# A change to a kernel

A Trainium2 kernel in raw Bass. Each change is traced through the code before it is run; then its result is given, and at the end why.

## The inputs

From the reference program:

~~~python
D_MODEL = 1024
BATCH = 1
SEQ = 256
DEPTH = 2
D_CONV = D_MODEL
CONV_GROUPS = 8
SHORT_CONV_K = 3
D_RNN = D_MODEL
RNN_HEADS = 4
RNN_HEAD_DIM = D_RNN // RNN_HEADS
RNN_CONV_K = 4
LRU_C = 8.0
N_BRANCH = 2
D_FF = 2816
D_IN = 3 * D_CONV + 2 * D_RNN + N_BRANCH * D_MODEL
SPLITS = (D_CONV, 2 * D_CONV, 3 * D_CONV, 3 * D_CONV + D_RNN, 3 * D_CONV + 2 * D_RNN)
ALPHA = (2.0 * DEPTH) ** 0.25
BETA = (8.0 * DEPTH) ** -0.25
LN_EPS = 1e-5
DEPTH_2 = 1
CHUNK = 64
QBLK = 128
EPS = 1e-6
REC_HEADS = 4
REC_DK = 128
REC_DV = 128
REC_W = REC_HEADS * REC_DV
ATT_HEADS = 8
ATT_DH = 64
ATT_W = ATT_HEADS * ATT_DH
IDX_HEADS = 8
IDX_DIM = 64
TOPK_MAX = 256
NUM_BUCKETS = 32
MAX_DISTANCE = 128
N_GROUPS = 4
EXPERTS_PER_GROUP = 4
N_EXPERTS = N_GROUPS * EXPERTS_PER_GROUP
TOP_K_EXPERTS = 2
D_EXPERT = 512
MIX_W = REC_W + ATT_W
D_IN_2 = int(sum(IN_SIZES))
IN_OFFSETS = tuple(int(o) for o in np.cumsum(IN_SIZES)[:-1])
_drawn_inputs = setup_inputs
def setup_inputs(seed=0):
    out = dict(first_inputs(seed))
    for name, value in second_inputs(seed + 1).items():
        if name != "x":
            out[name + "_2"] = value
    return out
def setup_inputs(seed=0):
    import zlib
    import numpy as np
    out = dict(_drawn_inputs(seed))
    spreads = {}
    factors = {'b_merge': 2.964,
     'rg_b': 6.037,
     'norm1_g_2': 3.137,
     'norm2_g_2': 8.0,
     'lb_logits_2': 8.0,
     'rec_out_g_2': 8.0,
     'q_norm_g_2': 8.0,
     'k_norm_g_2': 8.0,
     'idx_k_norm_g_2': 3.952,
     'idx_k_norm_b_2': 4.735,
     'attn_out_g_2': 8.0,
     'b_rg_2': 8.0,
     'b_re_2': 42.444}
    for name, (base, spread) in spreads.items():
        noise = np.random.default_rng([zlib.crc32(name.encode()), seed]).standard_normal(out[name].shape)
        drawn = base * np.exp(spread * noise) if base else spread * noise
        out[name] = __import__('jax').numpy.asarray(drawn.astype(out[name].dtype))
    for name, factor in factors.items():
        out[name] = (out[name] * factor).astype(out[name].dtype)
    return out
~~~

## The kernel

This version passes the check below. Parts that the changes do not touch are left out, as marked.

~~~python
from contextlib import ExitStack
import numpy as np
import concourse.bass as bass
from concourse import mybir
F32 = mybir.dt.float32
F32R = mybir.dt.float32r
U8 = mybir.dt.uint8
U32 = mybir.dt.uint32
I32 = mybir.dt.int32
ALU = mybir.AluOpType
ACT = mybir.ActivationFunctionType
AX_X = mybir.AxisListType.X
AX_XY = mybir.AxisListType.XY
P = 128
T = 256
TT = T // P
D = 1024
KD = D // P
DEPTH = 2
# ... lines 20 to 25 left out
RING = 3
UNIT = 2048
# ... lines 28 to 33 left out
UNITS_LAYER = OFF_FFN2 + UNITS_FFN
# ... lines 35 to 37 left out
EXPERTS = 16
OFF_WOUT2 = 16
UNITS_2 = 20
UNITS = DEPTH * UNITS_LAYER + UNITS_2
SLOTS = 128
# ... lines 43 to 49 stand in the diff
FAR = BLOCKS - 2
FAR_SLOT = FAR * SLOTS
FAR_BANKS = [5, 6, 7, 0]
NORM_FILL, MERGE_FILL, H1_FILL = 20, 18, 10
V_SC, V_RC, V_RCB, V_BM, V_RGB, V_A, NVEC = 0, 3, 7, 8, 10, 12, 13
# ... lines 55 to 71 left out
def constants():
    rel = np.arange(HANK) - 255
    far = np.maximum(np.abs(rel), 1).astype(np.float32)
    large = 8 + (np.log(far / np.float32(8)) / np.float32(np.log(16)) * np.float32(8)).astype(np.int32)
    bucket = np.where(rel > 0, 16, 0) + np.where(np.abs(rel) < 8, np.abs(rel), np.minimum(large, 15))
    onehot = (bucket[None, :] == np.arange(32)[:, None]).astype(np.float32)
    s, t = np.arange(P)[:, None], np.arange(P)[None, :]
    masks = [s == t] + [(s // (2 * h) == t // (2 * h)) & (s % (2 * h) < h) & (t % (2 * h) >= h)
# ... lines 80 to 88 stand in the diff
    return w[row:row + 256].reshape(2, P, D).transpose(1, 0, 2).reshape(P, UNIT)
def swiglu_units(steps):
    steps = list(steps)
    order = list(steps[0][:2])
    for before, (g, u, _) in zip(steps, steps[1:]):
        order += [g, u, before[2]]
    return order + [steps[-1][2]]
def weight_stream(a):
# ... lines 97 to 115 left out
    experts = [u for e in range(EXPERTS) for u in (*tall(w1[e]), *tall(w3[e]), rows(w2[e], 0), rows(w2[e], 256))]
    ada = a["w_ada_2"][0].reshape(DEPTH, KD // DEPTH, P, ADA_PIECES, 512).transpose(0, 3, 2, 1, 4)
    return np.stack(units), np.stack(experts), ada.reshape(DEPTH * ADA_PIECES, P, UNIT)
def expert_unit(b, j):
    if j < 4:
        return j + (6 * b - 2 if b else 0)
    return 6 * b + (4 + j if b < BLOCKS - 1 else j)
# ... lines 123 to 126 left out
def build(nc, t, out):
    ctx = ExitStack()
    with ctx:
        def sb(name, shape, dt=F32, scope=ctx):
            return scope.enter_context(nc.sbuf_tensor(name, shape, dt))
        def sem(name):
            return ctx.enter_context(nc.semaphore(name))
        raw = sb("raw", [P, RING, UNIT])
# ... lines 135 to 137 left out
        xT = sb("xT", [P, KD, 2, T], F32R)
        xThi, xTlo = (xT[:, :, part, :] for part in range(2))
        lnrow = sb("lnrow", [P, 2, D])
        mod = sb("mod", [P, 6 * D])
        eye = sb("eye", [P, P])
        zero_w = sb("zero_w", [P, P], F32R)
        ones = sb("ones", [P, P])
# ... lines 145 to 163 left out
        def bank(b, a=0, e=512):
            return ps[:, b * 512 + a:b * 512 + e]
# ... lines 166 to 244 left out
        route = ExitStack()
# ... lines 246 to 249 left out
        rlogT = sb("rlogT", [20, T], F32, route)
        rbias = sb("rbias", [P, 20], F32, route)
        rlog = sb("rlog", [P, TT, 20], F32, route)
        rt = sb("rt", [P, TT, 64], F32, route)
        falling = sb("falling", [P, 4], F32, route)
# ... lines 255 to 269 stand in the diff
        wlo3 = sb("wlo3", [P, UNIT], F32R, moe)
        raw5 = sb("raw5", [P, UNIT], F32, moe)
        tests = sb("tests", [P, 2, BATCH], F32, moe)
        far = sb("far", [P, TT, 2], F32, moe)
        share = sb("share", [P, 2, TT, SLOTS], F32, moe)
        oneh = sb("oneh", [P, 2, TT, BATCH], F32R, moe)
# ... lines 276 to 282 stand in the diff
        chosen = gated.rearrange("p (i s) -> p i s", i=TT)
        chosen2 = hide.rearrange("p (i s) -> p i s", i=TT)
# ... lines 285 to 290 stand in the diff
        loaded = [sem(f"loaded{s}") for s in range(RING)]
        hi_done = sem("hi_done")
        lo_done = sem("lo_done")
        used = sem("used")
# ... lines 295 to 313 left out
        xT_ps = sem("xT_ps")
        xThi_done = sem("xThi_done")
        xTlo_done = sem("xTlo_done")
# ... lines 317 to 339 left out
        ev = {name: sem(name) for name in (
# ... lines 341 to 343 left out
            "evac lvl_ready lvl_ps rec_in recv_ps rec_sq rec_ss rec_std "
            "ik_ps ik_mv ik_std ik_norm ikT_ps ikT qk_ss qk_std qk_norm qkT_ps qkT "
# ... lines 346 to 352 stand in the diff
        stored = [sem("stored0"), sem("stored1")]
        back = [sem("back0"), sem("back1")]
        BASE = ROUND_2
        N_H1, N_CAT, N_H2 = 3 * DEPTH, 3 * DEPTH + 1, 3 * DEPTH + 2
        EVAC_HOLD = 4
# ... lines 358 to 364 left out
        AV_BANK = [6, 0]
        FFN_DONE = DEPTH * 2 * FFN_STEPS
        XT_DONE = 4 * (N_H2 + 1)
        def expert_used(n):
            return used, UNITS + n
        def expert_hi_done(p):
            return hi_done, UNITS + p + 1
# ... lines 372 to 376 left out
        def unit_split(eng, p):
            eng.wait_ge(lo_done, RING + UNITS + p + 1)
# ... lines 379 to 388 left out
        CAT_TURNS = [(0, 0, 6), (0, 1, 7), (1, 0, 2), (1, 1, 3)]
        def logits(i):
            return lnrow[:, 1, :].rearrange("p (h s) -> p h s", s=P) if i == 0 else lg[:, :, :]
        def sp_block2(sp):
            for p in range(6 * BLOCKS):
                b, j = UNIT_OF[p]
                if p < RING:
                    sp.wait_ge(lo_done, UNITS - (UNITS - 1 - p) % RING + RING)
# ... lines 397 to 413 stand in the diff
                    cs = slice(512 * half, 512 * half + 512)
                    sp.wait_ge(ev["final"], 2 * half + i + 1)
                    sp.dma_start(out[0, i * P:(i + 1) * P, cs], x[:, i, cs]).then_inc(out_done, 16)
            sp.wait_ge(out_done, 16 * 2 * TT)
        def pool_block2(pool):
            pool.wait_ge(rows_free, 3 * DEPTH + 1)
            pool.dma_start(lnrow[:, 0, :], t["norm1_g_2"].partition_broadcast(P)).then_inc(ev["gain1_in"], 16)
# ... lines 421 to 427 left out
            for dst, src in loads:
                pool.dma_start(dst, src).then_inc(ev["block2_in"], 16)
            pool.wait_ge(ev["h1_free"], 1)
            pool.dma_start(lnrow[:, 0, :], t["norm2_g_2"].partition_broadcast(P)).then_inc(ev["gain2_in"], 16)
# ... lines 432 to 442 left out
            pool.dma_start(rw[:, :, 4:20], t["w_re_2"].rearrange("o (k p) n -> p (o k) n", p=P)).then_inc(ev["router_in"], 16)
            pool.dma_start(rbias[:, 0:4], t["b_rg_2"].partition_broadcast(P)).then_inc(ev["router_in"], 16)
# ... lines 445 to 465 stand in the diff
                pool.dma_start(t["yd"][b * SLOTS:(b + 1) * SLOTS, :], ybuf[:, b % 2, :]).then_inc(stored[b % 2], 16)
            g.memset(tests[0:1, :, :], 0.0)
            pool.drain()
# ... lines 469 to 482 stand in the diff
            for i in range(TT):
                for j in range(2):
                    pool.indirect_dma_start(raw[:, i, j * D:(j + 1) * D], None, t["yd"][0:FAR_SLOT + 1, :],
                                            bass.IndirectOffsetOnAxis(slot_i[:, i, j:j + 1], 0)).then_inc(back[i], 16)
        def pe_block2(pe, cols_unit, tokens_unit, rows_unit, transpose_x, keep_busy):
            mm = nc.tensor.matmul
            def mod_sums(r, b):
# ... lines 490 to 492 left out
                last.then_inc(ev[f"mod{r}_ps"], 1)
# ... lines 494 to 503 left out
            pe.wait_ge(xTlo_done, 4 * N_H1 + 4)
# ... lines 505 to 579 left out
            def turn_cat(j):
                half, i, b = CAT_TURNS[j]
# ... lines 582 to 614 left out
            pe.wait_ge(xTlo_done, 4 * N_CAT + 2)
# ... lines 616 to 625 left out
            weigh(1, range(4, 8)).then_inc(ev["av1_ps"], 1)
# ... lines 627 to 631 left out
            pe.wait_ge(xTlo_done, 4 * N_CAT + 4)
# ... lines 633 to 635 left out
            pe.wait_ge(xTlo_done, 4 * N_H2 + 4)
            pe.wait_ge(ev["rw_split"], 1)
            for k in range(KD):
                for j, (w, xp) in enumerate(((rwhi, xThi), (rwhi, xTlo), (rwlo, xThi))):
                    last = mm(ps[0:20, 4 * 512:4 * 512 + T], w[:, k, :], xp[:, k, :], start=k == 0 and j == 0,
                              stop=k == KD - 1 and j == 2)
            last.then_inc(ev["routeT_ps"], 1)
            pe.wait_ge(ev["routeT"], 1)
            for i in range(TT):
# ... lines 645 to 651 stand in the diff
            mm(bank(6, 16, 32), ones[:, :], both[:, 0, :], start=False, stop=True)
# ... lines 653 to 665 stand in the diff
                    pe.wait_ge(xTlo_done if (q - 3) % 2 else xThi_done, XT_DONE + (q - 3) // 2 + 1)
# ... lines 667 to 684 stand in the diff
                    last = mm(o, lo, wh[:, rs], start=False, stop=k == KD - 1)
                last.then_inc(used, 1)
# ... lines 687 to 693 left out
            def outputs(b, j):
# ... lines 695 to 710 left out
                last.then_inc(used, 1)
# ... lines 712 to 718 left out
            def far_products(b):
                n = b - FAR
                for half in range(2):
                    pe.wait_ge(ev["y_right"], FAR + 2 + (1 + half if n else 0))
                    for i in range(TT):
                        ins = mm(bank(FAR_BANKS[2 * half + i]), share[:, n, i, :], ybuf[:, b % 2, 512 * half:512 * half + 512],
                                 start=n == 0, stop=n == 1)
                        if n == 1:
                            ins.then_inc(ev["far_ps"], 1)
# ... lines 728 to 740 stand in the diff
                    if b == BLOCKS - 1:
                        turn_shares()
# ... lines 743 to 754 stand in the diff
            pe.wait_ge(ev["shareT"], 1)
            far_products(FAR)
            far_products(FAR + 1)
        def act_block2(act, turn, split_xT, silu, hid_hi):
            act_fn = nc.scalar.activation
            def rms_root(name):
                act.wait_ge(ev[f"ss{name}"], 1)
                act_fn(std[:, :, 0], var[:, :, 0], ACT.Sqrt).then_inc(ev[f"std{name}"], 1)
            def modulation(r, b):
                act.wait_ge(ev[f"mod{r}_ps"], 1)
                act_fn(mod[:, 2048 * r:2048 * r + 2048], banks(b, 4), ACT.Copy).then_inc(ev[f"mod{r}"], 1)
# ... lines 766 to 774 left out
            for u in range(16):
                turn(BASE, u)
                src = halves(u % EVAC_HOLD)
# ... lines 778 to 833 left out
            def cat_hi(j):
                half, i, b = CAT_TURNS[j]
                act.wait_ge(xT_ps, 4 * N_CAT + j + 1)
                act_fn(xThi[:, 4 * half:4 * half + 4, i * P:(i + 1) * P], turned(b), ACT.Copy).then_inc(xThi_done, 1)
# ... lines 838 to 852 left out
            act_fn(pT[:, 0:1].rearrange("p k h t -> p (k h t)"), prob_banks(0), ACT.Copy).then_inc(ev["pT0"], 1)
# ... lines 854 to 858 left out
            act_fn(pT[:, 0, 4:8].rearrange("p h t -> p (h t)"), bank(1), ACT.Copy).then_inc(ev["pT1_b"], 1)
            act.wait_ge(ev["att_ss"], 1)
            act_fn(nrm[:, 1, 16:24], nrm[:, 0, 16:24], ACT.Sqrt, bias=eps[:, 1:2]).then_inc(ev["att_std"], 1)
            act.wait_ge(ev["av1_ps"], 1)
# ... lines 863 to 866 left out
            cat_hi(2)
            cat_hi(3)
# ... lines 869 to 876 stand in the diff
                elif p >= SPLITS:
# ... lines 878 to 889 stand in the diff
            act_fn(rt[:, :, 32:33], rt[:, :, 32:33], ACT.Exp).then_inc(ev["rexp2"], 1)
            act_fn(spare[:, :], eps[:, 0:1], ACT.Silu)
            def freed(b, j):
                p = expert_unit(b, j) + SPLITS
# ... lines 894 to 917 stand in the diff
                        act_fn(share[:, :, :, :].rearrange("p n i s -> p (n i s)"), bank(5), ACT.Copy).then_inc(ev["shareT"], 1)
                if b >= 1:
                    act.wait_ge(ev["hT_ps"], b)
                    if b >= 2:
# ... lines 922 to 933 stand in the diff
                    for i in range(TT):
                        act.wait_ge(back[i], 32)
                        act_fn(raw[:, 2, i * D:(i + 1) * D], raw[:, i, 0:D], ACT.Identity,
                               scale=rt[:, i, 33:34]).then_inc(ev["first_w"], 1)
                if 1 <= b < BLOCKS:
                    freed(b - 1, 4)
                    act.wait_ge(*expert_used(expert_unit(b - 1, 5) + 1))
                    if b >= 3:
                        act.wait_ge(stored[(b - 1) % 2], stored_to(b - 3))
                    act_fn(ybuf[:, (b - 1) % 2, 0:512], bank(3), ACT.Copy).then_inc(ev["y_left"], 1)
                    freed(b - 1, 5)
        def dve_block2(dve, pieces, turn, split_xT, hid_lo, refine):
# ... lines 946 to 993 left out
            def select(n):
                b = 4 + 2 * (n % 2)
                v.copy_predicated(amat[:, :, :], levels[:, n:n + 1, :].to_broadcast([P, 2 * HEADS, P]),
                                  banks(b, 2).rearrange("p (m t) -> p m t", t=P))
# ... lines 998 to 1012 left out
            for u in range(16):
# ... lines 1014 to 1065 left out
                elif u == 14:
# ... lines 1067 to 1070 left out
                    for i in range(TT):
                        for half in range(2):
                            part = qkf[:, 16 * i + 8 * half:16 * i + 8 * half + 8, :]
# ... lines 1074 to 1110 left out
            def cat_lo(j):
                half, i, b = CAT_TURNS[j]
# ... lines 1113 to 1154 left out
            def att_norm(i):
# ... lines 1156 to 1166 left out
                weighed = (araw[:, :], bank(AV_BANK[1]))[i]
# ... lines 1168 to 1207 left out
            def expert_lo(p):
                if p >= SPLITS:
                    dve.wait_ge(*expert_used(p - SPLITS + 1))
                dve.wait_ge(*expert_hi_done(p))
                v.tensor_tensor(splits[p % SPLITS][1], raws[p % RAWS], splits[p % SPLITS][0].bitcast(F32),
                                ALU.subtract).then_inc(lo_done, 1)
# ... lines 1214 to 1231 left out
            v.tensor_tensor(R(8, 12), rlog[:, :, 0:4], four(R(0, 1)), ALU.subtract).then_inc(ev["rexp_in"], 1)
# ... lines 1233 to 1246 left out
            v.tensor_tensor(R(32, 33), R(2, 3), R(1, 2), ALU.subtract).then_inc(ev["rexp2_in"], 1)
            first(R(20, 24), 2, 28)
            def product_of(dst, which):
                v.tensor_tensor(dst.rearrange("p i (g j) -> p i g j", j=4), R(16, 20).unsqueeze(3).to_broadcast([P, TT, 4, 4]),
                                R(which, which + 4).unsqueeze(2).to_broadcast([P, TT, 4, 4]), ALU.mult)
            product_of(pick[:, 0], 24)
            product_of(pick[:, 1], 28)
            dve.drain()
# ... lines 1255 to 1319 stand in the diff
            dve.drain()
            v.reciprocal(R(3, 4), R(3, 4))
            v.reciprocal(R(33, 34), R(33, 34))
            dve.drain()
            v.tensor_tensor(R(34, 35), R(32, 33), R(33, 34), ALU.mult)
# ... lines 1325 to 1331 stand in the diff
                    v.tensor_scalar(other[:, i, :], iota[:, :], far[:, i, 1:2], rt[:, i, 34:35], ALU.is_equal, ALU.mult)
                dve.drain()
                for i in range(TT):
                    ins = v.tensor_tensor(tests[:, i, :], tests[:, i, :], other[:, i, :], ALU.add)
                ins.then_inc(ev["shares_in"], 1)
            def near_sum(i, half):
# ... lines 1338 to 1343 left out
                if half == 0:
                    v.tensor_tensor(acc, acc, row(mod, 5)[:, cs], ALU.mult)
# ... lines 1346 to 1356 stand in the diff
                    dve.wait_ge(hhi_done, FFN_DONE + b)
                    v.tensor_tensor(hTlo[:, :, :].rearrange("p f s -> p (f s)"), bank(2),
# ... lines 1359 to 1366 stand in the diff
                    if b >= 1:
# ... lines 1368 to 1375 stand in the diff
                                    ALU.mult).then_inc(ev["y_right"], 1)
                    near_sum(0, 0)
                    near_sum(0, 1)
                    near_sum(1, 1)
                if b >= 1:
                    freed(b - 1, 4)
                    dve.wait_ge(*expert_used(expert_unit(b - 1, 5) + 1))
                    if b >= 3:
                        dve.wait_ge(stored[(b - 1) % 2], stored_to(b - 3))
                    if b == BLOCKS:
                        v.tensor_tensor(ybuf[:, (b - 1) % 2, 0:512], bank(3), row(mod, 5)[:, 0:512], ALU.mult).then_inc(
                            ev["y_right"], 1)
                    v.tensor_tensor(ybuf[:, (b - 1) % 2, 512:], bank(4), row(mod, 5)[:, 512:], ALU.mult).then_inc(ev["y_right"], 1)
# ... lines 1389 to 1402 left out
        block = ctx.enter_context(nc.Block())
# ... lines 1404 to 1406 left out
        def _(sp):
            def load(rnd, slot):
                sp.wait_ge(lo_done, unit_no(rnd, slot) + 1)
                sp.dma_start(raw[:, slot, :], t["stream"][bass.ds(unit_no(rnd, slot), 1), :, :].rearrange(
                    "o p n -> p (o n)")).then_inc(loaded[slot], 16)
            sp.dma_start(eye[:, :], t["c_eye"]).then_inc(eye_in, 16)
            sp.dma_start(x[:, :, :], t["x"].rearrange("o (i p) d -> p (o i) d", p=P)).then_inc(x_in, 16)
# ... lines 1414 to 1420 left out
        def _(pool):
            for l in range(DEPTH):
                for v, name, n in ((V_SC, "sc_w", 3), (V_RC, "rc_w", 4), (V_RCB, "rc_b", 1), (V_BM, "b_merge", 2),
                                   (V_RGB, "rg_b", 2), (V_A, "a_param", 1)):
                    src = t[name][l:l + 1]
                    src = src.rearrange("o g (k c) -> (o g k) c", c=P) if len(src.shape) == 3 \
# ... lines 1427 to 1451 left out
        def _(pe):
# ... lines 1453 to 1530 left out
            def tokens_unit(rnd, slot, xh, xl, b):
                weights_ready(rnd, slot)
                for i in range(TT):
                    o = bank(b, i * T, (i + 1) * T)
                    for k in range(KD):
                        wh, wl = whi[:, slot, k * 256:(k + 1) * 256], wlo[:, slot, k * 256:(k + 1) * 256]
                        h, lo = xh[:, k, i * P:(i + 1) * P], xl[:, k, i * P:(i + 1) * P]
# ... lines 1538 to 1541 left out
            def rows_unit(rnd, slot, hh, hl, start, stop):
                weights_ready(rnd, slot)
                for i in range(TT):
                    for k in range(2):
                        h, lo = hh[:, k, i * P:(i + 1) * P], hl[:, k, i * P:(i + 1) * P]
# ... lines 1547 to 1558 left out
            def last_rows(units, parts, before, third_first):
                def part(j, bank_no):
# ... lines 1561 to 1565 left out
                    for k in range(2):
                        h, lo = hh[:, k, i * P:(i + 1) * P], hl[:, k, i * P:(i + 1) * P]
# ... lines 1568 to 1686 left out
        def _(act):
# ... lines 1688 to 1695 left out
            def split_xT(n):
                for i in range(TT):
                    for b in range(2):
                        act.wait_ge(xT_ps, n * 4 + (2 * i + b + 1))
                        ks = slice(4 * b, 4 * b + 4)
                        act_fn(xThi[:, ks, i * P:(i + 1) * P], xT_banks(i)[:, ks, :], ACT.Copy).then_inc(xThi_done, 1)
# ... lines 1702 to 1706 left out
            def rest_of(u, base, o):
                act.wait_ge(used, unit_no(*at(base, o)) + 1)
                src = banks(2 * u, 2).rearrange("p (c part t) -> p c part t", part=2, t=T)[:, :, 1, :]
# ... lines 1710 to 1744 left out
            for l in range(DEPTH):
# ... lines 1746 to 1750 left out
                with act.Fori(0, 2) as hf:
# ... lines 1752 to 1755 left out
                    for u, (name, a) in enumerate(HALF):
# ... lines 1757 to 1776 left out
                        src, free = proj(name, a)
# ... lines 1778 to 1823 left out
        def _(dve):
# ... lines 1825 to 1842 left out
            def split_xT(n):
                for i in range(TT):
                    for b in range(2):
                        dve.wait_ge(xThi_done, n * 4 + (2 * i + b + 1))
                        ks, sl = slice(4 * b, 4 * b + 4), slice(i * P, (i + 1) * P)
                        v.tensor_tensor(xTlo[:, ks, sl], xT_banks(i)[:, ks, :], xThi[:, ks, sl].bitcast(F32),
                                        ALU.subtract).then_inc(xTlo_done, 1)
# ... lines 1850 to 1932 left out
            def ada_piece(l, piece, parity, before):
                dve.drain()
                dve.wait_ge(ada_in[parity], l * (16 * ADA_PIECES // 2) + before * 16 + 16)
                part = mod[:, bass.ds(piece * 512, 512)]
# ... lines 1937 to 2168 left out
~~~

## The check

Each version is built for the chip and then run in the instruction-level simulator with its race detector on. The run must end, and the outputs must be finite and agree with the reference within bounds. A version can fail by a data race, a semaphore race, a deadlock, NaN or inf, wrong values, a read of memory that it has not written, or a refusal by the build. The simulator fills memory that was never written with NaN and refuses most reads of bytes that still belong to an earlier tile.

## Change 1, to the kernel above

~~~diff
--- before.py
+++ after.py
@@ -43,7 +43,8 @@
 EXTRA = (2 * T) // (SLOTS + 1)
 BLOCKS = EXPERTS + EXTRA
 BATCH = 2 * SLOTS
-BATCHES = (BLOCKS + 1) // 2
+BATCHES = 2
+LAST_OFFSET = 2 * T - SLOTS
 RAWS = 6
 SPLITS = 4
 D_EXPERT = 512
@@ -80,9 +81,8 @@
                         for h in (1, 2, 4, 8, 16, 32, 64)]
     levels = np.stack(masks, 1).astype(np.float32)
     eye = np.eye(P, dtype=np.float32)
-    block = np.repeat(np.arange(BLOCKS, dtype=np.float32), EXPERTS)
     return {"c_onehot": onehot, "c_levels": levels, "c_eye": eye, "c_flip": np.ascontiguousarray(eye[::-1]),
-            "c_before": (s < t).astype(np.float32), "c_iota": np.arange(BATCH, dtype=np.float32), "c_block": block}
+            "c_before": (s < t).astype(np.float32), "c_iota": np.arange(BATCH, dtype=np.float32)}
 def cols(w, col):
     return w[:, col:col + 256].reshape(KD, P, 256).transpose(1, 0, 2).reshape(P, UNIT)
 def rows(w, row):
@@ -255,15 +255,17 @@
         pick = sb("pick", [P, 3, TT, EXPERTS], F32, route)
         before = sb("before", [P, P], F32, route)
         iota = sb("iota", [P, BATCH], F32, route)
-        cblk = sb("cblk", [P, BLOCKS, EXPERTS], F32, route)
-        begun = sb("begun", [P, BLOCKS, EXPERTS], F32, route)
-        counts = sb("counts", [P, 3, EXPERTS], F32, route)
-        place = sb("place", [P, TT, EXPERTS], F32, route)
+        counts = sb("counts", [P, 8, EXPERTS], F32, route)
+        extra = sb("extra", [P, 3, EXTRA, EXPERTS], F32, route)
+        ranked = sb("ranked", [P, 48], F32, route)
+        place = sb("place", [P, 3, TT, EXPERTS], F32, route)
+        sits = sb("sits", [P, 2, TT, EXPERTS], F32, route)
+        sit = sb("sit", [P, 2, TT], F32, route)
         slot = sb("slot", [P, TT, 2], F32, route)
         slot_i = sb("slot_i", [P, TT, 2], U32, route)
-        emap_f = sb("emap_f", [P, BLOCKS], F32, route)
-        emap = sb("emap", [P, BLOCKS], I32, route)
-        xsel = [sb("xsel_hi", [P, 2, KD, BATCH], F32R, route), sb("xsel_lo", [P, 2, KD, BATCH], F32R, route)]
+        emap = sb("emap", [P, EXTRA], I32, route)
+        offs = sb("offs", [P, BLOCKS], I32, route)
+        xsel = sb("xsel", [P, 2, KD, 2 * T], F32R, route)
         route.close()
         moe = ExitStack()
         whi3 = sb("whi3", [P, UNIT], F32R, moe)
@@ -276,7 +278,7 @@
         hThi = sb("hThi", [P, 4, SLOTS], F32R, moe)
         hTlo = sb("hTlo", [P, 4, SLOTS], F32R, moe)
         moe.close()
-        raws = [raw[:, 0, :], raw[:, 1, :], raw[:, 2, :], mod[:, 0:UNIT], mod[:, UNIT:2 * UNIT], raw5[:, :]]
+        raws = [raw[:, 0, :], raw[:, 1, :], raw[:, 2, :], mod[:, 0:UNIT], raw5[:, :], mod[:, UNIT:2 * UNIT]]
         splits = [(whi[:, q, :], wlo[:, q, :]) for q in range(RING)] + [(whi3[:, :], wlo3[:, :])]
         gated = mod[:, 2 * UNIT:2 * UNIT + D_EXPERT]
         hide = mod[:, 2 * UNIT + D_EXPERT:2 * UNIT + 2 * D_EXPERT]
@@ -285,6 +287,8 @@
         ybuf = lnrow
         h2split = [xT[:, 4 * part:4 * part + 4].rearrange("p k a t -> p (k a t)").rearrange("p (i d) -> p i d", i=TT)
                    for part in range(2)]
+        xcur = [xT[:, 4 * n:4 * n + 4].rearrange("p k a t -> p (k a t)").rearrange("p (m s) -> p m s", s=SLOTS)
+                for n in range(2)]
         squares = lnrow[:, 1, :].rearrange("p (b c) -> p b c", b=2)
         table = lnrow[0:32, 1, 512:512 + HANK + A_HEADS]
         relv = lnrow[0:A_HEADS, 1, 512:512 + HANK]
@@ -346,7 +350,7 @@
             "rel_ps rel sc0_ps sc1_ps relu0 relu1 lg0_ps lg1_ps lg0 lg1 exp0 exp1 lg_ps0 lg_ps1 "
             "rec_norm rec_scaled pT0 pT1 pT1_b av0_ps av1_ps att_sq att_ss att_std "
             "rw_hi rw_split routeT_ps routeT route_ps rexp_in rexp rexp2_in rexp2 "
-            "tables_in h2_hi h2_lo picked rank_ps emap slots weighed oneh0 oneh "
+            "tables_in h2_hi h2_lo picked rank_ps begins extras xcur slots weighed oneh0 oneh "
             "hT_ps y_left y_right first_w final zero_row shares_in shareT_ps shareT far_ps").split()}
         out_done = sem("out_done")
         more_in = [sem(f"more_in{q}") for q in range(RING, RAWS)]
@@ -397,17 +401,22 @@
                 elif p == 3:
                     sp.wait_ge(ev["h1_free"], 1)
                 elif p == 4:
+                    sp.wait_ge(ev["av1_ps"], 1)
+                elif p == 5:
                     sp.wait_ge(x_done, 4 * N_H2 + 4)
                 elif p >= RAWS:
                     unit_split(sp, p - RAWS)
-                if p == 0:
-                    expert = 0
-                elif j == 0:
-                    if b == 1:
-                        sp.wait_ge(ev["emap"], 1)
-                    expert, last = sp.value_load(emap[0:1, b:b + 1], min_val=0, max_val=EXPERTS - 1), expert
-                e = expert if j < 4 or b == BLOCKS - 1 else last
-                src = t["experts"][bass.ds(e * 6 + j, 1), :, :]
+                if b < EXPERTS:
+                    src = t["experts"][b * 6 + j:b * 6 + j + 1, :, :]
+                else:
+                    if j == 0:
+                        if b == EXPERTS:
+                            sp.wait_ge(ev["extras"], 1)
+                            expert = 0
+                        m = b - EXPERTS
+                        expert, last = sp.value_load(emap[0:1, m:m + 1], min_val=0, max_val=EXPERTS - 1), expert
+                    e = expert if j < 4 or b == BLOCKS - 1 else last
+                    src = t["experts"][bass.ds(e * 6 + j, 1), :, :]
                 sp.dma_start(raws[p % RAWS], src.rearrange("o p n -> p (o n)")).then_inc(expert_loaded(p)[0], 16)
             for half in range(2):
                 for i in range(TT):
@@ -445,21 +454,13 @@
             pool.dma_start(rbias[:, 4:20], t["b_re_2"].partition_broadcast(P)).then_inc(ev["router_in"], 16)
             pool.dma_start(before[:, :], t["c_before"]).then_inc(ev["tables_in"], 16)
             pool.dma_start(iota[:, :], t["c_iota"].partition_broadcast(P)).then_inc(ev["tables_in"], 16)
-            pool.dma_start(cblk[:, :, :].rearrange("p b e -> p (b e)"), t["c_block"].partition_broadcast(P)).then_inc(
-                ev["tables_in"], 16)
             g = nc.gpsimd
-            def one_hot(c):
-                n = min(BATCH, SLOTS * BLOCKS - BATCH * c)
-                if c >= 2:
-                    pool.wait_ge(xT_ps, XT_DONE + 8 * (c - 1))
-                for i in range(TT):
-                    for j in range(2):
-                        g.tensor_scalar(tests[:, j, 0:n], iota[:, 0:n], float(BATCH * c), slot[:, i, j:j + 1], ALU.add,
-                                        ALU.is_equal)
-                    pool.drain()
-                    ins = g.tensor_tensor(oneh[:, c % 2, i, 0:n], tests[:, 0, 0:n], tests[:, 1, 0:n], ALU.add)
-                    pool.drain()
-                ins.then_inc(ev["oneh"], 1)
+            def expert_lo(p):
+                if p < RING:
+                    pool.wait_ge(used, UNITS - (UNITS - 1 - p) % RING)
+                pool.wait_ge(*expert_hi_done(p))
+                g.tensor_tensor(splits[p % SPLITS][1], raws[p % RAWS], splits[p % SPLITS][0].bitcast(F32),
+                                ALU.subtract).then_inc(lo_done, 1)
             def store(b):
                 pool.wait_ge(ev["y_left"], b + 1)
                 pool.wait_ge(ev["y_right"], b + 1)
@@ -469,14 +470,27 @@
             for half in range(2):
                 pool.dma_start(t["yd"][FAR_SLOT:FAR_SLOT + 1, 512 * half:512 * half + 512],
                                tests[0:1, :, :].rearrange("p a s -> p (a s)")).then_inc(ev["zero_row"], 16)
+            for p in range(SPLITS):
+                expert_lo(p)
             pool.wait_ge(ev["zero_row"], 32)
+            def columns(b):
+                pool.wait_ge(*((ev["begins"], 1) if b < EXPERTS else (ev["extras"], 1)))
+                offset = pool.value_load(offs[0:1, b:b + 1], min_val=0, max_val=LAST_OFFSET)
+                if b == 1:
+                    pool.wait_ge(xT_ps, XT_DONE + 8 * BATCHES)
+                    pool.wait_ge(xThi_done, XT_DONE + 4 * BATCHES)
+                    pool.wait_ge(xTlo_done, XT_DONE + 4 * BATCHES)
+                if b >= 3:
+                    pool.wait_ge(*expert_used(expert_unit(b - 2, 3) + 1))
+                g.tensor_copy(xcur[b % 2], xsel[:, :, :, bass.ds(offset, SLOTS)].rearrange("p a k s -> p (a k) s")
+                              ).then_inc(ev["xcur"], 1)
+            columns(1)
+            columns(2)
+            for b in range(FAR):
+                store(b)
+                if b + 3 < BLOCKS:
+                    columns(b + 3)
             pool.wait_ge(ev["slots"], 1)
-            one_hot(2)
-            for b in range(BLOCKS):
-                if b % 2 == 1 and b // 2 + 3 < BATCHES:
-                    one_hot(b // 2 + 3)
-                if b < FAR:
-                    store(b)
             unit_split(pool, expert_unit(BLOCKS - 1, 3))
             for b in (FAR - 2, FAR - 1):
                 pool.wait_ge(stored[b % 2], stored_to(b))
@@ -645,7 +659,7 @@
                 last = nc.tensor.transpose(bank(5, i * 32, i * 32 + 20), rlogT[:, i * P:(i + 1) * P], eye[0:20, 0:20])
             last.then_inc(ev["route_ps"], 1)
             pe.wait_ge(ev["picked"], 1)
-            pe.wait_ge(ev["tables_in"], 48)
+            pe.wait_ge(ev["tables_in"], 32)
             both = pick[:, 2]
             mm(bank(6, 0, 16), before[:, :], both[:, 0, :], start=True, stop=True)
             mm(bank(6, 16, 32), before[:, :], both[:, 1, :], start=True, stop=False)
@@ -653,13 +667,9 @@
             mm(bank(6, 32, 48), ones[:, :], both[:, 0, :], start=True, stop=False)
             mm(bank(6, 32, 48), ones[:, :], both[:, 1, :], start=False, stop=True).then_inc(ev["rank_ps"], 1)
             def gather(c, group):
-                n = min(BATCH, SLOTS * BLOCKS - BATCH * c)
                 q, pair, part = 8 * c + group, group // 2, group % 2
                 if group == 0:
-                    if c < 2:
-                        pe.wait_ge(ev["oneh0"], c + 1)
-                    else:
-                        pe.wait_ge(ev["oneh"], c - 1)
+                    pe.wait_ge(ev["oneh0"], c + 1)
                 if q == 1:
                     pe.wait_ge(ev["h2_lo"], 1)
                 if q >= 3:
@@ -667,18 +677,17 @@
                 for half in range(2):
                     k = 2 * pair + half
                     for i in range(TT):
-                        ins = mm(bank(5 + q % 3, half * BATCH, half * BATCH + n), h2split[part][:, i, k * P:(k + 1) * P],
-                                 oneh[:, c % 2, i, 0:n], start=i == 0, stop=i == TT - 1)
+                        ins = mm(bank(5 + q % 3, half * BATCH, (half + 1) * BATCH), h2split[part][:, i, k * P:(k + 1) * P],
+                                 oneh[:, c, i, :], start=i == 0, stop=i == TT - 1)
                 ins.then_inc(xT_ps, 1)
             def product(b, j):
                 p = expert_unit(b, j)
                 unit_split(pe, p)
                 wh, wl = splits[p % SPLITS]
-                c, s0 = b // 2 % 2, b % 2 * SLOTS
                 o = bank(j // 2)
                 for r in range(4):
                     k = 4 * (j % 2) + r
-                    h, lo = (m[:, c, k, s0:s0 + SLOTS] for m in xsel)
+                    h, lo = (xcur[b % 2][:, part * KD + k, :] if b else xsel[:, part, k, 0:SLOTS] for part in range(2))
                     rs = slice(r * D_EXPERT, (r + 1) * D_EXPERT)
                     mm(o, h, wh[:, rs], start=k == 0, stop=False)
                     mm(o, h, wl[:, rs], start=False, stop=False)
@@ -728,13 +737,12 @@
             for group in range(8):
                 gather(0, group)
             for b in range(BLOCKS + 1):
-                nxt = b // 2 + 1
-                groups = [4 * (b % 2) + n for n in range(4)] if nxt < BATCHES else []
                 if b < BLOCKS:
-                    if b % 2 == 0:
-                        pe.wait_ge(xThi_done, XT_DONE + 4 * (b // 2) + 4)
-                        pe.wait_ge(xTlo_done, XT_DONE + 4 * (b // 2) + 4)
-                    if b >= 1:
+                    if b == 0:
+                        pe.wait_ge(xThi_done, XT_DONE + 4)
+                        pe.wait_ge(xTlo_done, XT_DONE + 4)
+                    else:
+                        pe.wait_ge(ev["xcur"], b)
                         pe.wait_ge(silu_done, FFN_DONE + b)
                     product(b, 0)
                     product(b, 1)
@@ -743,12 +751,11 @@
                 if b >= 1:
                     turn_hidden(b - 1)
                 if b < BLOCKS:
-                    for group in groups[:2]:
-                        gather(nxt, group)
+                    if b == 0:
+                        for group in range(8):
+                            gather(1, group)
                     product(b, 2)
                     product(b, 3)
-                    for group in groups[2:]:
-                        gather(nxt, group)
                 if b >= 1:
                     outputs(b - 1, 4)
                     outputs(b - 1, 5)
@@ -869,8 +876,6 @@
             act.wait_ge(ev["router_in"], 64)
             act_fn(rwhi[:, :, :], rw[:, :, :], ACT.Copy).then_inc(ev["rw_hi"], 1)
             act_fn(spare[:, :], eps[:, 0:1], ACT.Sqrt)
-            rms_root("2")
-            split_xT(N_H2)
             def expert_hi(p):
                 if p < RING:
                     act.wait_ge(used, UNITS - (UNITS - 1 - p) % RING)
@@ -878,12 +883,14 @@
                     act.wait_ge(*expert_used(p - SPLITS + 1))
                 act.wait_ge(*expert_loaded(p))
                 act_fn(splits[p % SPLITS][0], raws[p % RAWS], ACT.Copy).then_inc(hi_done, 1)
-            expert_hi(0)
+            for p in range(RING):
+                expert_hi(p)
+            rms_root("2")
+            split_xT(N_H2)
+            expert_hi(RING)
             act.wait_ge(ev["routeT_ps"], 1)
             act_fn(rlogT[:, :], ps[0:20, 4 * 512:4 * 512 + T], ACT.Copy).then_inc(ev["routeT"], 1)
             act_fn(h2split[0], cat[:, :, :], ACT.Copy).then_inc(ev["h2_hi"], 1)
-            for p in range(1, SPLITS):
-                expert_hi(p)
             act.wait_ge(ev["rexp_in"], 1)
             act_fn(rt[:, :, 8:12], rt[:, :, 8:12], ACT.Exp).then_inc(ev["rexp"], 1)
             act.wait_ge(ev["rexp2_in"], 1)
@@ -894,24 +901,22 @@
                 if p < 6 * BLOCKS:
                     expert_hi(p)
             def select(c, pair):
-                n = min(BATCH, SLOTS * BLOCKS - BATCH * c)
                 q = 8 * c + 2 * pair
                 act.wait_ge(xT_ps, XT_DONE + q + 1)
-                if c >= 2 and pair == 0:
-                    act.wait_ge(*expert_used(expert_unit(2 * c - 3, 3) + 1))
-                src = bank(5 + q % 3).rearrange("p (k t) -> p k t", k=2)[:, :, 0:n]
-                act_fn(xsel[0][:, c % 2, 2 * pair:2 * pair + 2, 0:n], src, ACT.Copy).then_inc(xThi_done, 1)
+                src = bank(5 + q % 3).rearrange("p (k t) -> p k t", k=2)
+                act_fn(xsel[:, 0, 2 * pair:2 * pair + 2, c * BATCH:(c + 1) * BATCH], src, ACT.Copy).then_inc(xThi_done, 1)
             for pair in range(4):
                 select(0, pair)
             for b in range(BLOCKS + 1):
-                nxt = b // 2 + 1
-                pairs = [2 * (b % 2) + n for n in range(2)] if nxt < BATCHES else []
                 if b < BLOCKS:
                     freed(b, 0)
                     act.wait_ge(*expert_used(expert_unit(b, 1) + 1))
                     if b >= 1:
                         act.wait_ge(hid_done, FFN_DONE + b)
                     act_fn(gated, bank(0), ACT.Silu).then_inc(silu_done, 1)
+                    if b == 0:
+                        for pair in range(4):
+                            select(1, pair)
                     freed(b, 1)
                     if b == BLOCKS - 1:
                         act.wait_ge(ev["shareT_ps"], 1)
@@ -922,12 +927,8 @@
                         act.wait_ge(*expert_used(expert_unit(b - 2, 5) + 1))
                     act_fn(hThi[:, :, :].rearrange("p f s -> p (f s)"), bank(2), ACT.Copy).then_inc(hhi_done, 1)
                 if b < BLOCKS:
-                    for pair in pairs[:1]:
-                        select(nxt, pair)
                     freed(b, 2)
                     freed(b, 3)
-                    for pair in pairs[1:]:
-                        select(nxt, pair)
                 if b == BLOCKS:
                     act.wait_ge(ev["weighed"], 1)
                     unit_split(act, expert_unit(FAR, 4))
@@ -1255,65 +1256,90 @@
             v.tensor_tensor(pick[:, 2], pick[:, 0], pick[:, 1], ALU.add).then_inc(ev["picked"], 1)
             dve.wait_ge(ev["h2_hi"], 1)
             v.tensor_tensor(h2split[1], cat[:, :, :], h2split[0].bitcast(F32), ALU.subtract).then_inc(ev["h2_lo"], 1)
+            n_of, ranks = bank(6, 32, 48), bank(6, 0, 32).rearrange("p (i e) -> p i e", i=TT)
+            def by_tile(ap):
+                return ap.unsqueeze(1).to_broadcast([P, TT, EXPERTS])
             dve.wait_ge(ev["rank_ps"], 1)
-            dve.wait_ge(ev["tables_in"], 48)
-            v.tensor_scalar(counts[:, 0, :], bank(6, 32, 48), float(SLOTS), None, ALU.is_gt)
-            dve.drain()
-            v.tensor_tensor_scan(counts[:, 1, :], ones[:, 0:EXPERTS], counts[:, 0, :], 0.0, ALU.mult, ALU.add)
-            v.tensor_tensor(counts[:, 2, :], iota[:, 0:EXPERTS], counts[:, 0, :], ALU.subtract)
-            dve.drain()
-            v.tensor_tensor(counts[:, 2, :], counts[:, 2, :], counts[:, 1, :], ALU.add)
-            dve.drain()
-            v.scalar_tensor_tensor(place[:, :, :], counts[:, 2:3, :].to_broadcast([P, TT, EXPERTS]), float(SLOTS),
-                                   bank(6, 0, 32).rearrange("p (i e) -> p i e", i=TT), ALU.mult, ALU.add)
-            v.tensor_tensor(begun[:, :, :], counts[:, 2:3, :].to_broadcast([P, BLOCKS, EXPERTS]), cblk[:, :, :], ALU.is_le)
-            dve.drain()
-            v.tensor_tensor(pick[:, 0], pick[:, 0], place[:, :, :], ALU.mult)
-            v.tensor_tensor(pick[:, 1], pick[:, 1], place[:, :, :], ALU.mult)
-            v.tensor_reduce(emap_f[:, :], begun[:, :, :], AX_X, ALU.add)
+            dve.wait_ge(ev["tables_in"], 32)
+            v.tensor_tensor_scan(counts[:, 0, :], ones[:, 0:EXPERTS], n_of, 0.0, ALU.mult, ALU.add)
+            v.tensor_copy(ranked[:, :], bank(6, 0, 48))
+            dve.drain()
+            v.tensor_tensor(counts[:, 1, :], counts[:, 0, :], n_of, ALU.subtract)
+            dve.drain()
+            v.tensor_tensor(place[:, 0], by_tile(counts[:, 1, :]), ranks, ALU.add)
+            v.tensor_scalar(counts[:, 2, :], counts[:, 1, :], float(LAST_OFFSET), None, ALU.min)
             dve.drain()
             for j in range(2):
-                v.tensor_reduce(slot[:, :, j:j + 1], pick[:, j], AX_X, ALU.add)
-            v.tensor_scalar(emap[:, :], emap_f[:, :], -1.0, None, ALU.add).then_inc(ev["emap"], 1)
+                v.tensor_tensor(sits[:, j], pick[:, j], place[:, 0], ALU.mult)
+            v.tensor_copy(offs[:, 0:EXPERTS], counts[:, 2, :]).then_inc(ev["begins"], 1)
+            dve.drain()
+            v.tensor_reduce(sit[:, :, :], sits[:, :, :, :], AX_X, ALU.add)
             dve.drain()
             def first_one_hot(c):
                 for i in range(TT):
-                    v.tensor_scalar(chosen[:, i], iota[:, :], float(BATCH * c), slot[:, i, 0:1], ALU.add, ALU.is_equal)
+                    v.tensor_scalar(chosen[:, i], iota[:, :], float(BATCH * c), sit[:, 0, i:i + 1], ALU.add, ALU.is_equal)
                 dve.drain()
                 if c:
                     for i in range(TT):
-                        v.tensor_scalar(chosen2[:, i], iota[:, :], float(BATCH * c), slot[:, i, 1:2], ALU.add, ALU.is_equal)
+                        v.tensor_scalar(chosen2[:, i], iota[:, :], float(BATCH * c), sit[:, 1, i:i + 1], ALU.add, ALU.is_equal)
                     dve.drain()
                 for i in range(TT):
                     if c:
                         ins = v.tensor_tensor(oneh[:, c, i, :], chosen[:, i], chosen2[:, i], ALU.add)
                     else:
-                        ins = v.scalar_tensor_tensor(oneh[:, 0, i, :], iota[:, :], slot[:, i, 1:2], chosen[:, i],
+                        ins = v.scalar_tensor_tensor(oneh[:, 0, i, :], iota[:, :], sit[:, 1, i:i + 1], chosen[:, i],
                                                      ALU.is_equal, ALU.add)
                 ins.then_inc(ev["oneh0"], 1)
                 dve.drain()
             first_one_hot(0)
-            v.tensor_scalar(far[:, :, :], slot[:, :, :], float(FAR_SLOT), None, ALU.subtract)
-            v.tensor_scalar(slot_i[:, :, :], slot[:, :, :], float(FAR_SLOT), None, ALU.min).then_inc(ev["slots"], 1)
+            def slots():
+                begin, off, many, off_x = (counts[:, n, :] for n in (1, 2, 3, 4))
+                v.tensor_scalar(many, ranked[:, 32:48], float(SLOTS), None, ALU.is_gt)
+                v.tensor_scalar(off_x, begin, float(SLOTS), float(LAST_OFFSET), ALU.add, ALU.min)
+                v.scalar_tensor_tensor(counts[:, 5, :], iota[:, 0:EXPERTS], float(SLOTS), off, ALU.mult, ALU.subtract)
+                dve.drain()
+                v.tensor_tensor_scan(counts[:, 6, :], ones[:, 0:EXPERTS], many, 0.0, ALU.mult, ALU.add)
+                dve.drain()
+                for m in range(EXTRA):
+                    v.scalar_tensor_tensor(extra[:, 0, m, :], counts[:, 6, :], float(m + 1), many, ALU.is_equal, ALU.mult)
+                v.scalar_tensor_tensor(counts[:, 7, :], counts[:, 6, :], float(SLOTS), off_x, ALU.mult, ALU.subtract)
+                dve.drain()
+                for n, of in ((1, iota[:, 0:EXPERTS]), (2, off_x)):
+                    v.tensor_tensor(extra[:, n], extra[:, 0], of.unsqueeze(1).to_broadcast([P, EXTRA, EXPERTS]), ALU.mult)
+                v.scalar_tensor_tensor(counts[:, 7, :], counts[:, 7, :], float(SLOTS * (EXPERTS - 1)), counts[:, 5, :],
+                                       ALU.add, ALU.subtract)
+                dve.drain()
+                v.tensor_reduce(extra[:, 0, :, 0:1], extra[:, 1], AX_X, ALU.add)
+                v.tensor_reduce(extra[:, 0, :, 1:2], extra[:, 2], AX_X, ALU.add)
+                v.scalar_tensor_tensor(place[:, 1], ranked[:, 0:32].rearrange("p (i e) -> p i e", i=TT), float(SLOTS), by_tile(counts[:, 7, :]), ALU.is_ge, ALU.mult)
+                v.tensor_tensor(place[:, 2], by_tile(counts[:, 5, :]), place[:, 0], ALU.add)
+                dve.drain()
+                v.tensor_copy(emap[:, :], extra[:, 0, :, 0])
+                v.tensor_copy(offs[:, EXPERTS:], extra[:, 0, :, 1]).then_inc(ev["extras"], 1)
+                v.tensor_tensor(place[:, 1], place[:, 1], place[:, 2], ALU.add)
+                dve.drain()
+                for j in range(2):
+                    v.tensor_tensor(sits[:, j], pick[:, j], place[:, 1], ALU.mult)
+                dve.drain()
+                for j in range(2):
+                    v.tensor_reduce(slot[:, :, j:j + 1], sits[:, j], AX_X, ALU.add)
+                dve.drain()
+                v.tensor_scalar(far[:, :, :], slot[:, :, :], float(FAR_SLOT), None, ALU.subtract)
+                v.tensor_scalar(slot_i[:, :, :], slot[:, :, :], float(FAR_SLOT), None, ALU.min).then_inc(ev["slots"], 1)
             def freed(b, j):
                 p = expert_unit(b, j) + SPLITS
                 if p < 6 * BLOCKS:
                     expert_lo(p)
             def select(c, pair):
-                n = min(BATCH, SLOTS * BLOCKS - BATCH * c)
                 q = 8 * c + 2 * pair + 1
                 dve.wait_ge(xT_ps, XT_DONE + q + 1)
-                if c >= 2 and pair == 0:
-                    dve.wait_ge(*expert_used(expert_unit(2 * c - 3, 3) + 1))
-                src = bank(5 + q % 3).rearrange("p (k t) -> p k t", k=2)[:, :, 0:n]
-                v.tensor_copy(xsel[1][:, c % 2, 2 * pair:2 * pair + 2, 0:n], src).then_inc(xTlo_done, 1)
-            expert_lo(0)
+                src = bank(5 + q % 3).rearrange("p (k t) -> p k t", k=2)
+                v.tensor_copy(xsel[:, 1, 2 * pair:2 * pair + 2, c * BATCH:(c + 1) * BATCH], src).then_inc(xTlo_done, 1)
             for pair in range(4):
                 select(0, pair)
                 if pair == 0:
                     first_one_hot(1)
-            for p in range(1, SPLITS):
-                expert_lo(p)
+            unit_split(dve, SPLITS - 1)
             dve.wait_ge(ev["rexp2"], 1)
             v.tensor_reduce(R(3, 4), R(8, 12), AX_X, ALU.add)
             v.tensor_scalar(R(33, 34), R(32, 33), 1.0, None, ALU.add)
@@ -1325,7 +1351,6 @@
             dve.drain()
             v.tensor_tensor(R(33, 35), R(33, 35), R(3, 4).to_broadcast([P, TT, 2]), ALU.mult).then_inc(ev["weighed"], 1)
             def far_shares():
-                dve.wait_ge(ev["oneh"], BATCHES - 2)
                 other = share[:, :, :, :].rearrange("p n i s -> p n (i s)")
                 for i in range(TT):
                     v.tensor_scalar(tests[:, i, :], iota[:, :], far[:, i, 0:1], rt[:, i, 33:34], ALU.is_equal, ALU.mult)
@@ -1346,11 +1371,14 @@
                     dve.drain()
                 v.tensor_tensor(x[:, i, cs], x[:, i, cs], acc, ALU.add)
             for b in range(BLOCKS + 1):
-                nxt = b // 2 + 1
-                pairs = [2 * (b % 2) + n for n in range(2)] if nxt < BATCHES else []
                 if b < BLOCKS:
                     freed(b, 0)
+                    if b == 0:
+                        for pair in range(4):
+                            select(1, pair)
                     freed(b, 1)
+                if b == 2:
+                    slots()
                 if b == FAR:
                     far_shares()
                 if b >= 1:
@@ -1359,8 +1387,6 @@
                                     hThi[:, :, :].rearrange("p f s -> p (f s)").bitcast(F32),
                                     ALU.subtract).then_inc(hlo_done, 1)
                 if b < BLOCKS:
-                    for pair in pairs[:1]:
-                        select(nxt, pair)
                     freed(b, 2)
                     dve.wait_ge(*expert_used(expert_unit(b, 3) + 1))
                     dve.wait_ge(silu_done, FFN_DONE + b + 1)
@@ -1368,8 +1394,6 @@
                         dve.wait_ge(ev["hT_ps"], b)
                     v.tensor_tensor(hide, gated, bank(1), ALU.mult).then_inc(hid_done, 1)
                     freed(b, 3)
-                    for pair in pairs[1:]:
-                        select(nxt, pair)
                 if b == BLOCKS:
                     dve.wait_ge(ev["y_left"], FAR + 1)
                     v.tensor_tensor(ybuf[:, FAR % 2, 0:512], ybuf[:, FAR % 2, 0:512], row(mod, 5)[:, 0:512],
~~~

### Trace

1. Diff by hunk.
   - Constants: BATCHES=2, LAST_OFFSET=384, `c_block` dropped.
   - Route tiles: `cblk`, `begun`, `emap_f` go. `extra`, `ranked`, `sits`, `sit`, `offs` come, and `xsel` becomes [P,2,8,512].
   - `raws` 4 and 5 swap, and `xcur` views over xT appear.
   - Semaphores: `begins extras xcur` replace `emap`.
   - SP: p=4 waits `av1_ps`, p=5 waits x_done; static experts for b<16, `emap` for 16..18.
   - Pool: splits p=0..3 and copies windows into `xcur`; `one_hot` leaves.
   - PE: `tables_in` 32, two gather batches, `xcur` waits.
   - ACT: `expert_hi(0..2)` earlier, `select(1)` in b=0.
   - DVE: new placement arithmetic, `slots()` at b=2, no `expert_lo` for p<4.

2. Space. Removed small tiles: 1216+1216+192+128+76+76 = 2904 bytes. Added: 512+576+192+384+256+16+12+76 = 2024. `xsel` stays 32 KiB. The total shrinks.

3. Does the sorted layout hold every row? EXTRA=512//129=3, so BLOCKS=19, FAR=17. The scan gives inclusive sums, and minus `n_of` gives begin. `sit`=begin+rank runs over 0..511 exactly, since 256 tokens pick two experts each. One-hot batches c=0,1 fill all 512 columns of `xsel`, so no column stays unwritten.

4. Slot numbers. counts5 = 128e−off, so slot = 128e+sit−off. For begin=450, off=384, rank 0 sits at 66 inside the window. Rank≥128 adds counts7, which is 128·cum − off_x + 1920 − counts5; the slot is then 128(15+cum)+sit−off_x, block 16 for cum=1. n is at most 256, so one extra block suffices. Clamping off_x to 384 still covers 511. Unused extras give emap=0, offs=0: finite work that adds nothing to the output. The values are right.

5. DVE hazards. Each dependent step has a drain: counts1 before place0, sits before sit, many before the scan, `extra[:,0]` read before the reductions overwrite columns 0 and 1, counts7 drained before and after its in-place update. `sits` is reused at b=2, after the reduction into `sit`. The `extras` increment sits on the `offs` copy, with the emap copy just before it on the same engine; the Trainium skill gives VectorE a strict FIFO queue, and the last increment covers the group.

6. PSUM bank 6. Does gather q=1 overwrite ranks before `slots()`? `slots()` reads `ranked`, copied before first_one_hot(0), and q=0 waits `oneh0`≥1. Each instruction reads only one PSUM tensor (the scan's other input is `ones`; `by_tile` is SBUF), as the skill's PSUM page demands. Closed.

7. `xcur` shares bytes with `h2split`. Pool's columns(1) waits xT_ps ≥ XT_DONE+16 and both done counts ≥ XT_DONE+8, so all gathers and selects have finished. Shape: xT[:,4n:4n+4] has 4·2·256=2048 elements = 16·128. The xsel source merges a,k with steps 4096 and 512 into 16 steps of 512. Both match, and the Pool touches SBUF only.

8. Reuse of `xcur`. columns(3) waits expert_used(expert_unit(1,3)+1)=8 past UNITS, i.e. product(1,3) done. columns(18) waits unit(16,3). PE waits xcur≥b, and the b-th increment comes from columns(b). For b=0 the PE reads xsel columns 0..127, and expert 0 begins at 0. Closed.

9. Deadlock in b=0? PE: products 0,1, then gather(1), q=8..15, with q=15 waiting xThi ≥ XT_DONE+7. ACT: hi(4), silu (used 2), selects 1. DVE: lo(4), selects 1. Each runs before anything needing product(0,2). Pool columns(1) and (2) follow. Mid loop, iteration b needs columns(b), queued behind store(b−3), whose outputs run in iteration b−2. Last: b=15 issues columns(18), b=16 only stores. `extras` comes at DVE b=2, while SP needs it at b=16. No cycle.

10. SP expert variables. At b=16, j=0 loads expert; units (15,4),(15,5) are static. At b=17 `last` holds block 16's expert for (16,4),(16,5). At b=18 likewise, and its own j=4,5 take `expert`. Correct.

11. `lo_done` now has two incrementers. Pool adds p=0..3; DVE starts at p=4 after `unit_split(dve, 3)`, so that handover is ordered. At the front, can Pool's p=0 increment pass DVE's last streamed split? Pool waits hi_done UNITS+1 and `used` for slot 0's last unit, p=1 and p=2 wait their own. Whether another of the last units' lo could still be outstanding depends on the w_out turns in left-out lines. ACT reaches hi(0) only after cat_hi(3), whose transpose follows DVE's att_norm. The printed lines show no failure.

12. ACT's earlier hi(0..2) before rms_root("2"): they wait on `used` up to UNITS and on loads gated by lo_done. PE's remaining w_out products need cat_hi(3), already issued. No printed line makes them need rms2. hi(3) follows split_xT(N_H2), h1_free gates its load.

13. raws swap. p=5 into mod[2048:4096] waits x_done as p=4 did. p=4 into raw5 now starts after `av1_ps` and h1_free. Do older attention tiles lie under raw5 and get read later? The scope lines are left out; the chosen wait names the PE's last attention product, and nothing printed contradicts it. raw slots 0 and 1 used by `back` are not moved.

14. Removed waits. far_shares no longer waits `oneh` before writing `tests`. The zero-row DMA reads `tests`; Pool waits zero_row 32 before columns(1), PE's b≥1 products wait xcur, and DVE at b=17 has waited their `used`. Ordered. `chosen` in mod: silu writes `gated` only after PE saw xTlo_done+4, after DVE's first_one_hot(1). `tables_in` 32 equals two DMAs. Closed.

15. Forecast. Arithmetic, reuse and progress all close. The riskiest new access is Pool's write of xcur over h2split, closed by `pool.wait_ge(xT_ps, XT_DONE + 8 * BATCHES)`. Remaining doubt lies with raw5's earlier load and the lo_done handover, where the deciding lines are left out. A pass is expected.

Verdict before the run: it passes the check (chance of passing: 70 in 100).

### Result

The version failed with a semaphore race.

~~~text
SemaphoreRace: Pool (I-651) increments semaphore 104:lo_done from 239 to 240 and is not ordered after SP (I-94)'s wait for it >= 239, which can be met by DVE (I-14041) (incremented it to 239) and also by this update: on hardware the wait may pass after either.
~~~

## Trying a fix

SP's wait for `lo_done` >= 239 can be met by DVE's increment to 239, yet Pool's 239-to-240 increment follows neither. Step 11 left this handover open. In `sp_block2`, p=1 waits for `UNITS - (UNITS - 1 - p) % RING + RING`; 239 fits UNITS = 236 (likely, its terms being left out), so it means every streamed split. Pool's first `expert_lo(0)` waits only for `used` >= 235 and `hi_done`. ACT's `expert_hi(0)` needs p=0's load, which follows SP's wait for 238, so unit 235's low split may be outstanding. Moving splits 0 to 3 off DVE removed its program order. Pool must first wait for RING + UNITS; one wait before its loop orders all four increments. The handover back is already guarded by `unit_split(dve, SPLITS - 1)`.

~~~diff
--- before.py
+++ after.py
@@ -471,4 +471,5 @@
                 pool.dma_start(t["yd"][FAR_SLOT:FAR_SLOT + 1, 512 * half:512 * half + 512],
                                tests[0:1, :, :].rearrange("p a s -> p (a s)")).then_inc(ev["zero_row"], 16)
+            pool.wait_ge(lo_done, RING + UNITS)
             for p in range(SPLITS):
                 expert_lo(p)
~~~

Pool's increments to 240 through 243 now follow DVE's increment to 239, which is what SP's wait counted. DVE resumes only at 243, so both handovers are ordered. No cycle appears: DVE's last streamed split does not need the four expert splits. No count or tile changes. The remaining risk is a second fault hidden by the first, chiefly the earlier load into `raw5` or the timing of splits over left-out tiles. Chance of passing: 77 in 100.

The patched version passed the check.

The run confirms that one wait in Pool's queue cures the race, and that no second fault was hidden behind it in the simulator; the patched version was not run on a chip. The change is kept whole. Only the overlap of Pool's first low split with DVE's last streamed one is given up. A semaphore of its own for Pool's splits would also do, with more waits to rewrite. The try's UNITS = 236 is inferred, since the terms are left out.

## Why change 1 failed

A wait for at least a count must not be satisfiable by an increment that is ordered neither after the wait nor after the increments that it counted. The message names the first missing order, Pool's increment after SP's wait; the second, after DVE's increment to 239, is the one that the patch adds. Before the change every low split came from DVE, in queue order, so the count had one meaning. On a chip the early pass would let SP's DMA overwrite `raw` slot 1 while DVE may still read it; that was not run.

The trace in hindsight. Step 11 went wrong. It asked the right question, "can Pool's p=0 increment pass DVE's last streamed split?", then closed on "The printed lines show no failure." It never worked out the SP thresholds. With R = (UNITS - 1) % RING, p = 0 waits RING + UNITS - R, and the p equal to R waits the full RING + UNITS. Where R is not 0, the load of p = 0 can be released before the last streamed low split.

The step leaned on ACT reaching `expert_hi(0)` after `cat_hi(3)`. A `hi_done` wait shows a high split, not DVE's low one, and the printed Pool code had no `lo_done` wait before the first increment. Step 15 named the handover only as residual doubt and ranked the `xcur` write above it. Its other doubt, the earlier load into `raw5`, produced no failure in the patched version's run.

To carry over. When some increments of a counting semaphore move to another engine, compute every wait threshold near the handover. Each increment that could stand in for one that a wait for at least a count counted must be ordered after that wait, or after the increments that the wait counted. Putting the new engine's first increment after the old engine's last, as the patch does, is one way to get this.
